# A change to a kernel

A Trainium2 kernel in raw Bass. Each change is traced through the code before it is run; then its result is given, and at the end why.

## The inputs

From the reference program:

~~~python
D_MODEL = 1024
BATCH = 1
SEQ = 1024
DEPTH = 1
DEC_BATCH = 8
DEC_SEQ = 4
PAST_LEN = 4096
PAGE_SIZE = 128
N_Q_HEADS = 8
N_KV_HEADS = 2
Q_PER_KV = N_Q_HEADS // N_KV_HEADS
HEAD_DIM = 64
ATTN_WIDTH = N_Q_HEADS * HEAD_DIM
KV_WIDTH = N_KV_HEADS * HEAD_DIM
CMP_BLOCK = 32
CMP_STRIDE = 16
CMP_RATIO = CMP_BLOCK // CMP_STRIDE
SLC_BLOCK = 64
N_SELECT = 16
WINDOW = 512
WIN_Q_BLOCK = 128
SLC_Q_BLOCK = 64
SSM_WIDTH = D_MODEL // 2
SSM_GROUP = 16
N_SSM_GROUPS = SSM_WIDTH // SSM_GROUP
SSM_STATE = 64
DT_MIN = 1e-3
DT_MAX = 1e-1
N_BUCKETS = 32
MAX_DISTANCE = 128
D_FF = 4 * D_MODEL
IN_SPLITS = (ATTN_WIDTH,) + (KV_WIDTH,) * 6 + (3 * N_Q_HEADS, SSM_WIDTH, D_MODEL, D_MODEL)
IN_WIDTH = sum(IN_SPLITS)
RMS_EPS = 1e-6
NEG_INF = -1e30
TINY = 1e-30
kernel_name = 'nsa_s5_parallel_hybrid_step'
~~~

The reference program's inputs, by name, type and shape:

~~~text
x_prompt: float32 [1, 1024, 1024]
x_sample: float32 [8, 4, 1024]
cache_k_cmp: float32 [1, 320, 128, 2, 64]
cache_v_cmp: float32 [1, 320, 128, 2, 64]
cache_k_slc: float32 [1, 320, 128, 2, 64]
cache_v_slc: float32 [1, 320, 128, 2, 64]
cache_k_win: float32 [1, 8, 512, 2, 64]
cache_v_win: float32 [1, 8, 512, 2, 64]
state_ssm_re: float32 [1, 8, 32, 64]
state_ssm_im: float32 [1, 8, 32, 64]
page_table: int32 [8, 32]
c_prompt: float32 [1, 1024]
c_sample: float32 [8, 1024]
rel_bias: float32 [32, 8]
w_ada: float32 [1, 1024, 6144]
b_ada: float32 [1, 6144]
g_norm_mix: float32 [1, 1024]
g_norm_mlp: float32 [1, 1024]
w_in: float32 [1, 1024, 3864]
cmp_pe: float32 [1, 2, 32, 64]
cmp_w1: float32 [1, 2, 32, 64, 64]
cmp_b1: float32 [1, 2, 64]
cmp_w2: float32 [1, 2, 64, 64]
ssm_lambda_re: float32 [1, 32, 64]
ssm_lambda_im: float32 [1, 32, 64]
ssm_log_dt: float32 [1, 32]
ssm_b_re: float32 [1, 32, 64, 16]
ssm_b_im: float32 [1, 32, 64, 16]
ssm_c_re: float32 [1, 32, 16, 64]
ssm_c_im: float32 [1, 32, 16, 64]
ssm_d: float32 [1, 512]
w_glu: float32 [1, 512, 512]
w_br_attn: float32 [1, 512, 1024]
w_br_ssm: float32 [1, 512, 1024]
w_out: float32 [1, 1024, 1024]
w_ff1: float32 [1, 1024, 4096]
w_ff2: float32 [1, 4096, 1024]
g_final: float32 [1024]
~~~

## The kernel

This version passes the check below. Parts that the changes do not touch are left out, as marked.

~~~python
from contextlib import ExitStack
import numpy as np
import concourse.bass as bass
from concourse import mybir
ALU = mybir.AluOpType
ACT = mybir.ActivationFunctionType
F32 = mybir.dt.float32
F32R = mybir.dt.float32r
I32 = mybir.dt.int32
U32 = mybir.dt.uint32
AXX = mybir.AxisListType.X
P = 128
D = 1024
KD = D // P
T = 1024
TB = T // P
NSEQ, TS = 8, 4
NS = NSEQ * TS
NT = T + NS
SL = NT // 3
HQ, G, R, HD = 8, 2, 4, 64
# ... lines 22 to 26 left out
WIN = 512
F = 4 * D
SSM = D // 2
SG, SI, SP = 32, 16, 64
LC = 8
# ... lines 32 to 39 left out
U0 = GN0 + 3 * HQ
# ... lines 41 to 46 left out
def load_wait(eng, sem, n):
    eng.wait_ge(sem, 16 * n)
def stage_semaphores(nc, c, stage):
    taken = []
    def give_back():
        nc.clear_and_free_semaphores(taken)
        nc.all_engine_barrier()
    def sem(name):
        taken.append(nc.alloc_semaphore(name=f"{name}_{stage}"))
# ... lines 56 to 237 stand in the diff
        sq = sb("sq", [P, 4, SL])
# ... lines 239 to 260 stand in the diff
                    act.wait_ge(summed, i - 3)
                act.activation(sq[:, i % 4, :], src[:, k, sl(s)], ACT.Square).then_inc(squared, 1)
            for s in range(3):
                act.wait_ge(summed, KD * (s + 1))
                act.activation(rstd[:, s, :], e.bank[s][:, 0:SL], ACT.Sqrt, bias=e.eps, scale=1.0 / D).then_inc(root, 1)
# ... lines 266 to 268 left out
        def _(pe):
            for i in range(NU):
                s, k = i // KD, i % KD
                pe.wait_ge(squared, i + 1)
# ... lines 273 to 283 stand in the diff
                dve.wait_ge(rstd_set, s + 1)
# ... lines 285 to 293 stand in the diff
                        dve.tensor_tensor(ds, ds, amp[:, k, 1:NC9].unsqueeze(2).to_broadcast([P, NSEQ, TS]), ALU.mult).then_inc(amp_set, 1)
# ... lines 295 to 306 stand in the diff
    MAGIC = float(1.5 * 2 ** 23)
    PI2 = float(np.nextafter(np.float32(TWO_PI), np.float32(0)))
    NP = 2 * LC + 1
    with ExitStack() as c:
        sb = lambda n, s, d=F32: c.enter_context(nc.sbuf_tensor(n, s, d))
        sem = stage_semaphores(nc, c, "ssm")
        U = sb("U", [P, SG, LC, SI])
        small = sb("small", [SI, SG * LC * SI])
        Us = small[0:NSEQ, :].rearrange("p (g k i) -> p g k i", g=SG, k=LC)
        hall = small[:, :].rearrange("p (g k i) -> p g k i", g=SG, k=LC)
# ... lines 317 to 325 stand in the diff
        Tm = big[:, 0:SG * P].rearrange("p (g k o) -> p g k o", g=SG, k=LC)
        zT = big[:, :].rearrange("p (q t) -> p q t", q=4)
        Fre = sb("Fre", [P, NJ, LC + 1, SI])
        Fim = sb("Fim", [P, NJ, LC + 1, SI])
        rtab = e.ossmT[:, :, :].rearrange("p q t -> p (q t)")
        Rre = rtab[:, 0:NJ * E1].rearrange("p (j n) -> p j n", j=NJ)
# ... lines 332 to 337 stand in the diff
        t1 = sb("t1", [P, H8, E1])
        Bre = sb("Bre", [P, NJ, SI])
# ... lines 340 to 360 left out
        mag = sb("mag", [P, NJ, NP])
# ... lines 362 to 368 stand in the diff
        block = c.enter_context(nc.Block())
        ident = e.ident
        NU = LC + TS
        NG3 = -(-SG // 3)
# ... lines 373 to 379 stand in the diff
            for b, s in ((Bre, e.b_re), (Bim, e.b_im)):
                sp.dma_start(b[:, :, :], s[0].rearrange("(j g) p i -> (g p) j i", g=2)).then_inc(S["s_b"], 16)
            for i, s in enumerate((e.c_re, e.c_im)):
                for q in range(4):
                    for d in range(2):
                        sp.dma_start(cdup[:, i, q, d, :], s[0, 8 * q:8 * q + 8].rearrange("g o p -> (g o) p")).then_inc(S["s_c"], 16)
            for i, s in enumerate((e.state_re, e.state_im)):
                sp.dma_start(x0row[:, i, :], s[0].rearrange("n (j g) p -> (n j) (g p)", g=2)).then_inc(S["s_x0"], 16)
            sp.dma_start(dT[:, :], e.ssm_d[0].rearrange("(g i) -> i g", i=SI), allow_slow_non_contiguous=True).then_inc(S["s_d"], 16)
            sp.wait_ge(S["s_hall"], 1)
# ... lines 390 to 403 stand in the diff
            def link(ins):
                n[0] += 1
                ins.then_inc(S["s_pchain"], 1)
# ... lines 407 to 415 left out
            while m < NCH:
                wrb = wr.unsqueeze(2).to_broadcast([P, NJ, m])
# ... lines 418 to 425 stand in the diff
                link(pool.tensor_tensor(bi, ar, wib, ALU.mult))
                link(pool.tensor_tensor(t2, ai, wrb, ALU.mult))
# ... lines 428 to 435 left out
            pool.sem_inc(S["s_r"], 1)
        @block.tensor
        def _(pe):
# ... lines 439 to 447 left out
            mm.then_inc(S["s_x0T"], 1)
            load_wait(pe, S["s_c"], 16)
            for i in range(2):
# ... lines 451 to 457 stand in the diff
                    pe.wait_ge(S["s_uc"], i - 1)
# ... lines 459 to 627 left out
        def _(dve):
# ... lines 629 to 682 left out
            dve.wait_ge(S["s_cT"], 1)
            for i in range(2):
                src = bank[3 + i][:, :].rearrange("p (j g o) -> p j g o", g=2, o=SI)
                for h in range(2):
# ... lines 687 to 693 stand in the diff
                q = LC + 1 + k
                link(tt(Gre[:, :, k, :], BBre[:, :, :], tG(pr, q, SI), ALU.mult))
# ... lines 696 to 710 left out
            load_wait(dve, S["s_d"], 1)
            link(tt(dI[:, :, :], dT[:, :].unsqueeze(2).to_broadcast([SI, SG, SI]),
                    ident[0:SI, 0:SI].unsqueeze(1).to_broadcast([SI, SG, SI]), ALU.mult))
# ... lines 714 to 719 stand in the diff
                link(dve.tensor_copy(M[:, :, :], mag[:, jj, LC].unsqueeze(2).to_broadcast([P, H8, E1])))
# ... lines 721 to 771 left out
        sb = lambda n, s, d=F32: c.enter_context(nc.sbuf_tensor(n, s, d))
        sem = stage_semaphores(nc, c, "proj")
# ... lines 774 to 778 left out
        block = c.enter_context(nc.Block())
        win = e.w_in[0].rearrange("(k p) n -> p k n", p=P)
        NQ = 3 * (R + 1)
        bank = e.bank
# ... lines 783 to 851 left out
        def _(act):
            for i in range(NQ):
                f, s = i // 3, i % 3
                act.wait_ge(s_q, i + 1)
                if f < R:
                    act.activation(e.qT[:, f, s * SL:(s + 1) * SL], bank[i % 4][:, 0:SL], ACT.Copy, scale=HD ** -0.5).then_inc(s_qc, 1)
                else:
                    act.activation(e.gates[:, s * SL:(s + 1) * SL], bank[i % 4][0:3 * HQ, 0:SL], ACT.Sigmoid).then_inc(s_qc, 1)
        @block.vector
        def _(dve):
            for i in range(2 * (TB + 1)):
                tb, h = i // 2, i % 2
                dve.wait_ge(s_kv, i + 1)
                dve.tensor_copy(kv[0:rows(tb), tb, h * 3 * KVW:(h + 1) * 3 * KVW], bank[4 + h][0:rows(tb), 0:3 * KVW]).then_inc(s_kvc, 1)
            for tb in range(TB + 1):
                n = rows(tb)
                dve.wait_ge(s_t, tb + 1)
                dve.tensor_copy(e.kT[:, :, tb * P:tb * P + n],
                                bank[6 + tb % 2][:, 0:2 * P].rearrange("p (c n) -> p c n", c=2)[:, :, 0:n]).then_inc(s_tc, 1)
def stage_tables(nc, e):
    with ExitStack() as c:
        sb = lambda n, s, d=F32: c.enter_context(nc.sbuf_tensor(n, s, d))
        sem = stage_semaphores(nc, c, "tab")
# ... lines 875 to 886 left out
        block = c.enter_context(nc.Block())
        bank = e.bank
# ... lines 889 to 955 left out
        def _(act):
            act.wait_ge(s_line, 2)
            act.activation(e.bc[:, :, :], bank[1][:, 0:16 * HQ].rearrange("p (c h) -> p h c", h=HQ), ACT.Copy).then_inc(s_bc, 1)
# ... lines 959 to 974 left out
def stage_compress(nc, e):
    NI = 2 + 2 * NSEQ
    NCK = [T // CHK] * 2 + [PAST // CHK] * (2 * NSEQ)
    NBT = [4] * 2 + [8] * (2 * NSEQ)
    first = [sum(NBT[:i]) for i in range(NI + 1)]
    with ExitStack() as c:
        sb = lambda n, s, d=F32: c.enter_context(nc.sbuf_tensor(n, s, d))
        sem = stage_semaphores(nc, c, "cmp")
# ... lines 983 to 992 left out
        block = c.enter_context(nc.Block())
        bank = e.bank
        rows = [x.rearrange("a b (c s) g d -> (a b c) (s g d)", s=CHK) for x in (e.cache_k_cmp, e.cache_v_cmp)]
        @block.sync
        def _(sp):
            for i, src in enumerate((e.p_k_cmp, e.p_v_cmp)):
                if i:
                    sp.wait_ge(s_tr, first[1])
                for g in range(G):
                    sp.dma_start(byg[0:64, 0, g, :, :], src[0, 0].rearrange("(c s) g d -> c s g d", s=CHK)[:, :, g, :]).then_inc(s_pl[i], 16)
        @block.gpsimd
        def _(pool):
            for i in range(2, NI):
                n, kv = (i - 2) // 2, i % 2
                if i >= 4:
                    pool.wait_ge(s_by, i - 3)
                for half in range(2):
                    col = 2 * n + half
                    pool.indirect_dma_start(raw[:, i % 2, half, :], None, rows[kv],
                                            bass.IndirectOffsetOnAxis(ap=e.rowidx[:, col:col + 1], axis=0)).then_inc(s_raw[i % 2], 16)
# ... lines 1013 to 1066 left out
        def hidden(act, i):
            C = NCK[i]
# ... lines 1069 to 1074 left out
        def _(act):
            for i in range(NI):
                C = NCK[i]
# ... lines 1078 to 1092 left out
        def _(dve):
# ... lines 1094 to 1102 left out
            def keep(i):
# ... lines 1104 to 1108 left out
                elif i == 1:
                    for g in range(G):
                        ins = dve.tensor_copy(e.vcp[:, 2 * g * HD:(2 * g + 1) * HD], o[0:C, g * HD:(g + 1) * HD])
                elif kv == 0:
                    ins = dve.tensor_copy(e.kcT[:, n, :], o[:, 0:C])
                else:
                    ins = dve.tensor_copy(e.vc[:, n, :, :], o[:, 0:2 * P].rearrange("p (h f) -> p h f", h=2))
                ins.then_inc(s_out, 1)
            for i in range(NI):
                C = NCK[i]
                if i >= 2:
                    regroup(i)
                for b in range(NBT[i]):
                    if (first[i] + b) % 2 == 1:
# ... lines 1123 to 1125 left out
                        src, dst = move(i, b)
# ... lines 1127 to 1137 left out
CMP, SLC, WND = range(3)
def prompt_units():
    for qb in range(TB):
        for r in range(R):
            for br in (CMP, WND, SLC):
                for g in range(G):
                    lo = 0 if br != WND else max(0, qb - WIN // P) * P
                    hi = 8 * qb + 7 if br == CMP else (qb + 1) * P
                    yield qb, r, br, g, lo, hi - lo
def stage_prompt(nc, e):
    U = list(prompt_units())
    NU = len(U)
# ... lines 1150 to 1153 left out
    with ExitStack() as c:
        sb = lambda n, s, d=F32: c.enter_context(nc.sbuf_tensor(n, s, d))
        sem = stage_semaphores(nc, c, "prompt")
# ... lines 1157 to 1159 left out
        nmax = sb("nmax", [P, 4])
# ... lines 1161 to 1168 stand in the diff
        def _(pe):
# ... lines 1170 to 1184 left out
            def turn(u):
# ... lines 1186 to 1195 left out
            def values(u):
                qb, r, br, _, lo, n = U[u]
                pe.wait_ge(s_pt, grp0[u + 1])
                if u % 6 == 1 and u >= 12:
                    pe.wait_ge(s_o, u // 6 - 1)
                for t in range(tiles[u]):
                    m = min(P, n - t * P)
                    for g in range(G):
                        va = 2 * g * HD
# ... lines 1205 to 1209 left out
            for u in range(NU + 4):
                if u < NU:
                    scores(u)
                if 2 <= u < NU + 2:
# ... lines 1214 to 1219 stand in the diff
                for y in range(ngrp[u]):
                    t0, t1 = 4 * y, min(4 * y + 4, tiles[u])
# ... lines 1222 to 1239 left out
        def _(dve):
            bias_n = [0]
            def bias(dst, src):
# ... lines 1243 to 1264 left out
            def scale(u):
# ... lines 1266 to 1278 left out
                dve.tensor_scalar(p, p, x, gT[:, qb, br * HQ + h:br * HQ + h + 1], ALU.mult, ALU.mult).then_inc(s_p, 1)
            def output(x):
# ... lines 1281 to 1286 stand in the diff
                if u >= 1:
# ... lines 1288 to 1294 stand in the diff
    W = PAST + NS
# ... lines 1296 to 1299 left out
    NTL = TSLC + 33
    with ExitStack() as c:
        sb = lambda n, s, d=F32: c.enter_context(nc.sbuf_tensor(n, s, d))
        sem = stage_semaphores(nc, c, "decode")
# ... lines 1304 to 1320 left out
        s_gs, s_gd, s_used, s_wused, s_vused, s_cs, s_cse, s_blk, s_sel, s_kt, s_ktc, s_ks, s_ksc, s_x, s_e, s_w, s_t, s_tc, s_pv, s_o = (
# ... lines 1322 to 1324 left out
        block = c.enter_context(nc.Block())
        bank = e.bank
# ... lines 1327 to 1347 left out
        def _(pool):
            for x in range(NBAT * 16):
                b, kv, m, half = x // 16, x // 8 % 2, x // 2 % 4, x % 2
                if x >= NR:
                    pool.wait_ge(s_used, x - NR + 1)
                col = 2 * (M * b + m) + half
                pool.indirect_dma_start(ring[:, x % NR].rearrange("p s x -> p (s x)"), None, rows[kv],
                                        bass.IndirectOffsetOnAxis(ap=e.rowidx[:, col:col + 1], axis=0)).then_inc(s_ring[x % NR], 16)
# ... lines 1356 to 1590 left out
        mm = pe.matmul(out, whi[:, kw, :], xhi(kx), start=False, stop=(i == n - 1))
# ... lines 1592 to 1594 left out
        sem = stage_semaphores(nc, c, "split")
        h_loaded, hi_set, lo_set = sem("h_loaded"), sem("hi_set"), sem("lo_set")
        block = c.enter_context(nc.Block())
        pairs = ((e.oT, e.ohi, e.olo), (e.ossmT, e.shi, e.slo))
        @block.sync
        def _(sp):
            sp.dma_start(e.mixT[:, :, :], e.h_keep).then_inc(h_loaded, 16)
            load_wait(sp, h_loaded, 1)
        @block.scalar
        def _(act):
            for raw, hi, _ in pairs:
                for k in range(4):
                    act.activation(hi[:, k, :], raw[:, k, :], ACT.Copy).then_inc(hi_set, 1)
        @block.vector
        def _(dve):
            for i, (raw, hi, lo) in enumerate(pairs):
                for k in range(4):
                    dve.wait_ge(hi_set, 4 * i + k + 1)
                    dve.tensor_tensor(lo[:, k, :], raw[:, k, :], hi[:, k, :], ALU.subtract).then_inc(lo_set, 1)
def stage_merge(nc, e):
    with ExitStack() as c:
        sb = lambda n, s, d=F32: c.enter_context(nc.sbuf_tensor(n, s, d))
        sem = stage_semaphores(nc, c, "merge")
        hhi, hlo = sb("hhi", [P, KD, NT], F32R), sb("hlo", [P, KD, NT], F32R)
        wraw, whi, wlo, w_loaded, w_hi, w_split, w_used = weight_slots(sb, sem, "_merge")
# ... lines 1620 to 1622 left out
        products, sigmoids, scaled, mixed = sem("products"), sem("sigmoids"), sem("scaled"), sem("mixed")
        block = c.enter_context(nc.Block())
        win = e.w_in[0].rearrange("(k p) n -> p k n", p=P)
        NLOAD = 3 * KD
        bank = e.bank
        sl = lambda s: slice(s * SL, (s + 1) * SL)
# ... lines 1629 to 1692 left out
        def _(pool):
            for x in range(NLOAD):
                split_weights_lo(pool, x, wraw, whi, wlo, w_hi, w_split)
# ... lines 1696 to 1717 left out
    ins = dve.scalar_tensor_tensor(out=e.xT[:, f, a:a + m], in0=psum[:, 0:m], scalar=gx[:, 0:1], in1=e.xT[:, f, a:a + m],
                                   op0=ALU.mult, op1=ALU.add)
# ... lines 1720 to 1724 left out
        ins = dve.tensor_tensor(e.xT[:, f, a + m:a + SL], e.xT[:, f, a + m:a + SL], tmp, ALU.add)
# ... lines 1726 to 1728 left out
        sb = lambda n, s, d=F32: c.enter_context(nc.sbuf_tensor(n, s, d))
        sem = stage_semaphores(nc, c, "out")
        mhi, mlo = sb("mhi", [P, KD, NT], F32R), sb("mlo", [P, KD, NT], F32R)
        wraw, whi, wlo, w_loaded, w_hi, w_split, w_used = weight_slots(sb, sem, "_out")
        tmp = sb("tmp", [P, NS])
        x_loaded, m_hi, m_split, products, added, chain = (sem(n) for n in ("x_loaded", "m_hi", "m_split", "products", "added", "chain"))
        block = c.enter_context(nc.Block())
        bank = e.bank
        sl = lambda s: slice(s * SL, (s + 1) * SL)
        @block.sync
        def _(sp):
            for x in range(KD):
                if x >= NRAW:
                    sp.wait_ge(w_split, x - NRAW + 1)
                sp.dma_start(wraw[:, x % NRAW], e.w_out[0].rearrange("(k p) n -> p k n", p=P)[:, :, x * P:(x + 1) * P])\
                  .then_inc(w_loaded[x % NRAW], 16)
                if x == 0:
                    sp.dma_start(e.xT[:, :, :], e.x_keep).then_inc(x_loaded, 16)
# ... lines 1747 to 1761 left out
        def _(act):
            for s in range(3):
                act.activation(mhi[:, :, sl(s)], e.mixT[:, :, sl(s)], ACT.Copy).then_inc(m_hi, 1)
                if s == 0:
                    split_weights_hi(act, 0, wraw, whi, w_loaded, w_hi, w_used)
            for x in range(1, KD):
                split_weights_hi(act, x, wraw, whi, w_loaded, w_hi, w_used)
        @block.gpsimd
        def _(pool):
            for x in range(KD):
                split_weights_lo(pool, x, wraw, whi, wlo, w_hi, w_split)
# ... lines 1773 to 1784 left out
def stage_mlp(nc, e):
    FH = WK
    NQ = F // P // FH
    with ExitStack() as c:
        sb = lambda n, s, d=F32: c.enter_context(nc.sbuf_tensor(n, s, d))
        sem = stage_semaphores(nc, c, "mlp")
        ahi, alo = sb("ahi", [P, FH, NT], F32R), sb("alo", [P, FH, NT], F32R)
        wraw, whi, wlo, w_loaded, w_hi, w_split, w_used = weight_slots(sb, sem, "_mlp")
        sq = sb("sqr", [P, 3, SL])
        tmp = sb("tmp2", [P, NS])
        ups, relus, squares, a_hi, a_split, downs, added, chain = (sem(n) for n in ("ups", "relus", "squares", "a_hi", "a_split", "downs", "added", "chain"))
        block = c.enter_context(nc.Block())
        bank = e.bank
# ... lines 1798 to 1800 left out
        sl = lambda s: slice(s * SL, (s + 1) * SL)
        loads = NQ * (FH + KD)
        @block.sync
        def _(sp):
            for x in range(loads):
                q, l = divmod(x, FH + KD)
                if x >= NRAW:
                    sp.wait_ge(w_split, x - NRAW + 1)
                a = (q * FH + l) * P
                src = w1[:, :, a:a + P] if l < FH else w2[:, q * FH:(q + 1) * FH, (l - FH) * P:(l - FH + 1) * P]
                sp.dma_start(wraw[:, x % NRAW], src).then_inc(w_loaded[x % NRAW], 16)
# ... lines 1812 to 1839 left out
            def hi(u):
                act.wait_ge(squares, u + 1)
                if u % NU1 == 0 and u:
                    act.wait_ge(downs, u // NU1 * NU2)
                act.activation(ahi[:, u % NU1 // 3, sl(u % 3)], sq[:, u % 3, :], ACT.Copy).then_inc(a_hi, 1)
# ... lines 1845 to 1861 left out
        def _(pool):
            for x in range(loads):
                split_weights_lo(pool, x, wraw, whi, wlo, w_hi, w_split)
# ... lines 1865 to 1886 left out
def stage_store(nc, e):
    with ExitStack() as c:
        sb = lambda n, s, d=F32: c.enter_context(nc.sbuf_tensor(n, s, d))
        sem = stage_semaphores(nc, c, "store")
        yrow = sb("yrow", [P, 3, D])
        s_t, s_tc = sem("s_t"), sem("s_tc")
        block = c.enter_context(nc.Block())
        rows = lambda tb: P if tb < TB else NS
        bank = e.bank
# ... lines 1896 to 1907 left out
        def _(act):
            for u in range(2 * (TB + 1)):
                tb, h = u // 2, u % 2
                n = rows(tb)
                act.wait_ge(s_t, u + 1)
                if h == 0 and tb >= 3:
                    load_wait(act, e.y_stored[tb % 3], tb // 3)
                act.activation(yrow[0:n, tb % 3, h * 512:(h + 1) * 512], bank[u % 4][0:n, :], ACT.Copy).then_inc(s_tc, 1)
        @block.sync
        def _(sp):
            for tb in range(TB + 1):
                n = rows(tb)
                sp.wait_ge(s_tc, 2 * tb + 2)
                dst = e.y_prompt[0, tb * P:(tb + 1) * P, :] if tb < TB else e.y_sample.rearrange("n t d -> (n t) d")
                sp.dma_start(dst, yrow[0:n, tb % 3, :]).then_inc(e.y_stored[tb % 3], 16)
            for i in range(3):
                load_wait(sp, e.y_stored[i], 3)
def stages(nc, e):
    kept, mix, parts, late, last = (ExitStack() for _ in range(5))
# ... lines 1927 to 1938 stand in the diff
        e.qT = sb("qT", [P, R, NT])
# ... lines 1940 to 1945 left out
    with outer:
        with attn:
# ... lines 1948 to 1965 left out
            e.oT = outer.enter_context(nc.sbuf_tensor("oT", [P, R, NT], F32, side="right"))
# ... lines 1967 to 1975 left out
    with late:
        e.xT = last.enter_context(nc.sbuf_tensor("xT_late", [P, KD, NT], F32, side="right"))
# ... lines 1978 to 1996 stand in the diff
     e.state_re, e.state_im, e.page_table, e.c_prompt, e.c_sample, e.rel_bias, e.w_ada, e.b_ada, g_mix, g_mlp, e.w_in,
     e.cmp_pe, e.cmp_w1, e.cmp_b1, e.cmp_w2, e.lam_re, e.lam_im, e.log_dt, e.b_re, e.b_im, e.c_re, e.c_im, e.ssm_d,
     e.w_glu, e.w_br_attn, e.w_br_ssm, e.w_out, e.w_ff1, e.w_ff2, g_final, e.consts_in, e.onehot_in) = ins
# ... lines 2000 to 2004 left out
    with ExitStack() as c:
        sb = lambda n, s, d=F32: c.enter_context(nc.sbuf_tensor(n, s, d))
        e.ps = c.enter_context(nc.psum_tensor("ps", [P, 8 * 512], F32))
# ... lines 2008 to 2013 stand in the diff
        e.ones = e.consts[:, C_ONES:C_ONES + P]
        e.eps = e.consts[:, C_EPS:C_EPS + 1]
        e.winmask = e.consts[:, C_WINM:C_WINM + P]
        e.sumr = e.consts[:, C_SUMR:C_SUMR + P]
# ... lines 2018 to 2024 stand in the diff
def plan_consts():
# ... lines 2026 to 2082 left out
~~~

## The check

Each version is built for the chip and then run in the instruction-level simulator with its race detector on. The run must end, and the outputs must be finite and agree with the reference within bounds. A version can fail by a data race, a semaphore race, a deadlock, NaN or inf, wrong values, a read of memory that it has not written, or a refusal by the build. The simulator fills memory that was never written with NaN and refuses most reads of bytes that still belong to an earlier tile. The race detector takes semaphore waits and drains, with what follows from them, as order. Queue order serves between TensorE's matmuls and transposes, except in the row-tile case below; on another engine it does not order a compute instruction's write after an earlier compute instruction's read, whatever the distance. It also counts as data races, when nothing orders them, two engines on one PSUM bank and 32-partition quadrant, reads included; two matmuls from different row tiles of one tiling mode into one bank and quadrant; and two Pool instructions in which different Q7 cores both read or both write the same 16 partitions, the cores being counted from each operand's start partition. A wait on an engine's compute instruction covers its earlier compute instructions. Most reads of SBUF or PSUM bytes last written under another tensor's name are refused, padding included.

## Change 1, to the kernel above

~~~diff
--- before.py
+++ after.py
@@ -56,182 +56,101 @@
         return taken[-1]
     c.callback(give_back)
     return sem
+NC9 = 1 + NSEQ
+ADA_EARLY = 2 * KD
+def ada_products(pe, out, w, scT):
+    for k in range(KD):
+        mm = pe.matmul(out, w[:, k, :], scT[:, k, :], start=(k == 0), stop=(k == KD - 1))
+    return mm
 def stage_inputs(nc, e):
-    NC9 = 1 + NSEQ
+    NBLK = ADA_EARLY // 4
     with ExitStack() as c:
         sb = lambda n, s, d=F32: c.enter_context(nc.sbuf_tensor(n, s, d))
         sem = stage_semaphores(nc, c, "in")
         xrow = sb("xrow", [P, 3, D])
         crow = sb("crow", [NC9, D])
         srow = sb("srow", [NC9, D])
-        scT = sb("scT", [P, KD, NC9])
         vrow = sb("vrow", [3 * KD, P])
-        brow = sb("brow", [1, 6 * D])
-        one9 = sb("one9", [1, NC9])
-        wada = sb("wada", [P, 2, KD, 512])
-        modrow = sb("modrow", [NC9, 2, 512])
-        s_const, s_cond, s_vec, s_bada = sem("s_const"), sem("s_cond"), sem("s_vec"), sem("s_bada")
-        s_x = [sem(f"s_x{i}") for i in range(3)]
-        s_wada = [sem(f"s_wada{i}") for i in range(2)]
-        s_silu, s_one, s_cT, s_cTc, s_vT, s_vTc = (sem(n) for n in ("s_silu", "s_one", "s_cT", "s_cTc", "s_vT", "s_vTc"))
-        s_xT, s_xTc, s_mod, s_modc, s_mT, s_mTc = (sem(n) for n in ("s_xT", "s_xTc", "s_mod", "s_modc", "s_mT", "s_mTc"))
+        brow = sb("brow", [6 * KD, P])
+        wada = sb("wada", [P, NBLK, KD, 512])
+        const_loaded, cond_loaded, vec_loaded, bias_loaded = sem("const_loaded"), sem("cond_loaded"), sem("vec_loaded"), sem("bias_loaded")
+        x_loaded = [sem(f"x_loaded{i}") for i in range(3)]
+        w_loaded = [sem(f"w_loaded{i}") for i in range(NBLK)]
+        silu_done, cond_turned, cond_kept, vec_turned, vec_kept, x_turned, x_kept, mod_done, mod_kept = (sem(n) for n in (
+            "silu_done", "cond_turned", "cond_kept", "vec_turned", "vec_kept", "x_turned", "x_kept", "mod_done", "mod_kept"))
         block = c.enter_context(nc.Block())
         wview = e.w_ada[0].rearrange("(k p) n -> p k n", p=P)
-        NBLK = 6 * D // 512
         def tokens(tb):
             return P if tb < TB else NS
         @block.sync
         def _(sp):
-            sp.dma_start(crow[0:1, :], e.c_prompt).then_inc(s_cond, 16)
-            sp.dma_start(crow[1:NC9, :], e.c_sample).then_inc(s_cond, 16)
-            sp.dma_start(e.consts[:, :], e.consts_in).then_inc(s_const, 16)
-            sp.dma_start(brow[:, :], e.b_ada).then_inc(s_bada, 16)
+            sp.dma_start(crow[0:1, :], e.c_prompt).then_inc(cond_loaded, 16)
+            sp.dma_start(crow[1:NC9, :], e.c_sample).then_inc(cond_loaded, 16)
+            sp.dma_start(e.consts[:, :], e.consts_in).then_inc(const_loaded, 16)
+            sp.dma_start(brow[:, :], e.b_ada.rearrange("a (k p) -> (a k) p", p=P)).then_inc(bias_loaded, 16)
             for i in range(NBLK):
-                if i >= 2:
-                    sp.wait_ge(s_mod, i - 1)
-                sp.dma_start(wada[:, i % 2], wview[:, :, i * 512:(i + 1) * 512]).then_inc(s_wada[i % 2], 16)
-        @block.gpsimd
-        def _(pool):
-            pool.memset(one9[:, :], 1.0).then_inc(s_one, 1)
+                sp.dma_start(wada[:, i], wview[:, :, i * 512:(i + 1) * 512]).then_inc(w_loaded[i], 16)
+            sp.dma_start(e.wu[:, :, :], e.w_in[0].rearrange("(k p) n -> p k n", p=P)[:, :, U0:U0 + SSM]).then_inc(e.wu_loaded, 16)
         @block.scalar
         def _(act):
             for i, g in enumerate((e.g_norm_mix, e.g_norm_mlp, e.g_final)):
-                act.dma_start(vrow[i * KD:(i + 1) * KD, :], g).then_inc(s_vec, 16)
+                act.dma_start(vrow[i * KD:(i + 1) * KD, :], g).then_inc(vec_loaded, 16)
             for tb in range(TB + 1):
                 if tb >= 3:
-                    act.wait_ge(s_xT, 2 * (tb - 2))
+                    act.wait_ge(x_turned, 2 * (tb - 2))
                 n = tokens(tb)
                 src = e.x_prompt[0, tb * P:(tb + 1) * P, :] if tb < TB else e.x_sample.rearrange("n t d -> (n t) d")
-                act.dma_start(xrow[0:n, tb % 3, :], src).then_inc(s_x[tb % 3], 16)
+                act.dma_start(xrow[0:n, tb % 3, :], src).then_inc(x_loaded[tb % 3], 16)
                 if tb == 2:
-                    load_wait(act, s_cond, 2)
-                    act.activation(srow[:, :], crow[:, :], ACT.Silu).then_inc(s_silu, 1)
+                    load_wait(act, cond_loaded, 2)
+                    act.activation(srow[:, :], crow[:, :], ACT.Silu).then_inc(silu_done, 1)
         @block.tensor
         def _(pe):
-            load_wait(pe, s_const, 1)
-            pe.wait_ge(s_silu, 1)
+            load_wait(pe, const_loaded, 1)
+            pe.wait_ge(silu_done, 1)
             for k in range(KD):
                 mm = pe.transpose(e.bank[0][:, k * NC9:(k + 1) * NC9], srow[:, k * P:(k + 1) * P], e.ident[0:NC9, 0:NC9])
-            mm.then_inc(s_cT, 1)
-            load_wait(pe, s_vec, 3)
-            pe.transpose(e.bank[1][:, 0:3 * KD], vrow[:, :], e.ident[0:3 * KD, 0:3 * KD]).then_inc(s_vT, 1)
+            mm.then_inc(cond_turned, 1)
+            load_wait(pe, vec_loaded, 3)
+            load_wait(pe, bias_loaded, 1)
+            pe.transpose(e.bank[1][:, 0:3 * KD], vrow[:, :], e.ident[0:3 * KD, 0:3 * KD])
+            pe.transpose(e.bank[1][:, 3 * KD:9 * KD], brow[:, :], e.ident[0:6 * KD, 0:6 * KD]).then_inc(vec_turned, 1)
             for tb in range(TB + 1):
                 n = tokens(tb)
-                load_wait(pe, s_x[tb % 3], tb // 3 + 1)
+                load_wait(pe, x_loaded[tb % 3], tb // 3 + 1)
                 for h in range(2):
                     j = 2 * tb + h
                     if j >= 2:
-                        pe.wait_ge(s_xTc, j - 1)
+                        pe.wait_ge(x_kept, j - 1)
                     for k in range(4):
                         kk = 4 * h + k
                         mm = pe.transpose(e.bank[2 + h][:, k * P:k * P + n], xrow[0:n, tb % 3, kk * P:(kk + 1) * P],
                                           e.ident[0:n, 0:n])
-                    mm.then_inc(s_xT, 1)
-            pe.wait_ge(s_cTc, 1)
-            pe.wait_ge(s_one, 1)
-            load_wait(pe, s_bada, 1)
-            def turn(i):
-                pe.wait_ge(s_modc, i + 1)
-                if i >= 2:
-                    pe.wait_ge(s_mTc, i - 1)
+                    mm.then_inc(x_turned, 1)
+            pe.wait_ge(cond_kept, 1)
+            for i in range(NBLK):
+                load_wait(pe, w_loaded[i], 1)
                 for q in range(4):
-                    mm = pe.transpose(e.bank[6 + i % 2][:, q * NC9:(q + 1) * NC9], modrow[:, i % 2, q * P:(q + 1) * P],
-                                      e.ident[0:NC9, 0:NC9])
-                mm.then_inc(s_mT, 1)
-            for i in range(NBLK):
-                load_wait(pe, s_wada[i % 2], i // 2 + 1)
-                if i >= 2:
-                    pe.wait_ge(s_modc, i - 1)
-                out = e.bank[4 + i % 2][0:NC9, :]
-                for k in range(KD):
-                    pe.matmul(out, scT[:, k, :], wada[:, i % 2, k, :], start=(k == 0), stop=False)
-                pe.matmul(out, one9[:, :], brow[:, i * 512:(i + 1) * 512], start=False, stop=True).then_inc(s_mod, 1)
-                if i >= 1:
-                    turn(i - 1)
-            turn(NBLK - 1)
+                    f = 4 * i + q
+                    mm = ada_products(pe, e.bank[4][:, f * NC9:(f + 1) * NC9], wada[:, i, :, q * P:(q + 1) * P], e.scT)
+                mm.then_inc(mod_done, 1)
         @block.vector
         def _(dve):
-            dve.wait_ge(s_cT, 1)
-            dve.tensor_copy(scT[:, :, :], e.bank[0][:, 0:KD * NC9].rearrange("p (k n) -> p k n", k=KD)).then_inc(s_cTc, 1)
-            dve.wait_ge(s_vT, 1)
-            dve.tensor_copy(e.vec[:, :], e.bank[1][:, 0:3 * KD]).then_inc(s_vTc, 1)
+            dve.wait_ge(cond_turned, 1)
+            dve.tensor_copy(e.scT[:, :, :], e.bank[0][:, 0:KD * NC9].rearrange("p (k n) -> p k n", k=KD)).then_inc(cond_kept, 1)
+            dve.wait_ge(vec_turned, 1)
+            dve.tensor_copy(e.vec[:, :], e.bank[1][:, 0:9 * KD]).then_inc(vec_kept, 1)
             for tb in range(TB + 1):
                 n = tokens(tb)
                 for h in range(2):
-                    dve.wait_ge(s_xT, 2 * tb + h + 1)
+                    dve.wait_ge(x_turned, 2 * tb + h + 1)
                     dve.tensor_copy(e.xT[:, 4 * h:4 * h + 4, tb * P:tb * P + n],
-                                    e.bank[2 + h][:, :].rearrange("p (k n) -> p k n", k=4)[:, :, 0:n]).then_inc(s_xTc, 1)
-            def keep(i):
-                dve.wait_ge(s_mT, i + 1)
-                dve.tensor_copy(e.mod[:, 4 * i:4 * i + 4, :],
-                                e.bank[6 + i % 2][:, 0:4 * NC9].rearrange("p (q n) -> p q n", q=4)).then_inc(s_mTc, 1)
-            for i in range(NBLK):
-                dve.wait_ge(s_mod, i + 1)
-                if i >= 2:
-                    dve.wait_ge(s_mT, i - 1)
-                dve.tensor_copy(modrow[:, i % 2, :], e.bank[4 + i % 2][0:NC9, :]).then_inc(s_modc, 1)
-                if i >= 1:
-                    keep(i - 1)
-            keep(NBLK - 1)
-def stage_norm(nc, e, tag, src, dst, gain, shift=None, scale=None):
-    NC9 = 1 + NSEQ
-    with ExitStack() as c:
-        sb = lambda n, s, d=F32: c.enter_context(nc.sbuf_tensor(n + tag, s, d))
-        sem = stage_semaphores(nc, c, "norm" + tag)
-        sq = sb("sq", [P, 4, SL])
-        rstd = sb("rstd", [P, NT])
-        amp = sb("amp", [P, KD, NC9])
-        s_sq, s_ssq, s_sqrt, s_amp, s_r, s_n, s_h = (sem(n) for n in ("s_sq", "s_ssq", "s_sqrt", "s_amp", "s_r", "s_n", "s_h"))
-        block = c.enter_context(nc.Block())
-        NU = 3 * KD
-        @block.scalar
-        def _(act):
-            for i in range(NU):
-                s, k = i // KD, i % KD
-                if i >= 4:
-                    act.wait_ge(s_ssq, i - 3)
-                act.activation(sq[:, i % 4, :], src[:, k, s * SL:(s + 1) * SL], ACT.Square).then_inc(s_sq, 1)
-            act.wait_ge(s_ssq, NU)
-            for s in range(3):
-                act.activation(rstd[:, s * SL:(s + 1) * SL], e.bank[s][:, 0:SL], ACT.Sqrt, bias=e.eps, scale=1.0 / D)\
-                   .then_inc(s_sqrt, 1)
-        @block.tensor
-        def _(pe):
-            for i in range(NU):
-                s, k = i // KD, i % KD
-                pe.wait_ge(s_sq, i + 1)
-                pe.matmul(e.bank[s][:, 0:SL], e.ones[:, :], sq[:, i % 4, :], start=(k == 0), stop=(k == KD - 1))\
-                  .then_inc(s_ssq, 1)
-        @block.vector
-        def _(dve):
-            g = e.vec[:, gain * KD:(gain + 1) * KD]
-            if scale is not None:
-                dve.tensor_scalar(amp[:, :, :], e.mod[:, scale * KD:(scale + 1) * KD, :], 1.0, None, ALU.add).then_inc(s_amp, 1)
-                dve.wait_ge(s_amp, 1)
-                dve.tensor_tensor(amp[:, :, :], amp[:, :, :], g.unsqueeze(2).to_broadcast([P, KD, NC9]), ALU.mult)\
-                   .then_inc(s_amp, 1)
-            for s in range(3):
-                dve.wait_ge(s_sqrt, s + 1)
-                dve.reciprocal(rstd[:, s * SL:(s + 1) * SL], rstd[:, s * SL:(s + 1) * SL]).then_inc(s_r, 1)
-            dve.wait_ge(s_r, 3)
-            if scale is not None:
-                dve.wait_ge(s_amp, 2)
-            for k in range(KD):
-                dve.tensor_tensor(dst[:, k, :], src[:, k, :], rstd[:, :], ALU.mult).then_inc(s_n, 1)
-                dve.wait_ge(s_n, k + 1)
-                if scale is None:
-                    dve.tensor_scalar(dst[:, k, :], dst[:, k, :], g[:, k:k + 1], None, ALU.mult).then_inc(s_h, 1)
-                    continue
-                dve.tensor_scalar(dst[:, k, 0:T], dst[:, k, 0:T], amp[:, k, 0:1], e.mod[:, shift * KD + k, 0:1],
-                                  ALU.mult, ALU.add).then_inc(s_h, 1)
-                ds = dst[:, k, T:NT].rearrange("p (n t) -> p n t", t=TS)
-                dve.tensor_tensor(ds, ds, amp[:, k, 1:NC9].unsqueeze(2).to_broadcast([P, NSEQ, TS]), ALU.mult)\
-                   .then_inc(s_h, 1)
-                dve.wait_ge(s_h, 3 * k + 2)
-                dve.tensor_tensor(ds, ds, e.mod[:, shift * KD + k, 1:NC9].unsqueeze(2).to_broadcast([P, NSEQ, TS]),
-                                  ALU.add).then_inc(s_h, 1)
-def stage_norm_split(nc, e, tag, src, gain, shift, scale):
-    NC9 = 1 + NSEQ
+                                    e.bank[2 + h][:, :].rearrange("p (k n) -> p k n", k=4)[:, :, 0:n]).then_inc(x_kept, 1)
+            dve.wait_ge(vec_kept, 1)
+            dve.wait_ge(mod_done, NBLK)
+            dve.tensor_tensor(e.mod[:, 0:ADA_EARLY, :], e.bank[4][:, 0:ADA_EARLY * NC9].rearrange("p (f n) -> p f n", n=NC9),
+                              e.vec[:, 3 * KD:3 * KD + ADA_EARLY].unsqueeze(2).to_broadcast([P, ADA_EARLY, NC9]), ALU.add).then_inc(mod_kept, 1)
+def stage_norm(nc, e, tag, src, gain, shift=None, scale=None, dst=None, keep=None):
     with ExitStack() as c:
         sb = lambda n, s, d=F32: c.enter_context(nc.sbuf_tensor(n + tag, s, d))
         sem = stage_semaphores(nc, c, "norm" + tag)
@@ -239,22 +158,33 @@
         rstd = sb("rstd", [P, 3, SL])
         amp = sb("amp", [P, KD, NC9])
         hn = sb("hn", [P, 4, SL])
-        squared, summed, root, amp_set, rstd_set, scaled, moved, hi_set, lo_set = (sem(n) for n in (
-            "squared", "summed", "root", "amp_set", "rstd_set", "scaled", "moved", "hi_set", "lo_set"))
+        squared, summed, root, amp_set, rstd_set, scaled, moved, hi_set, lo_set, src_kept = (sem(n) for n in (
+            "squared", "summed", "root", "amp_set", "rstd_set", "scaled", "moved", "hi_set", "lo_set", "src_kept"))
         block = c.enter_context(nc.Block())
         NU = 3 * KD
         sl = lambda s: slice(s * SL, (s + 1) * SL)
         M = T - 2 * SL
+        freed = moved if dst is not None else lo_set
+        if keep is not None:
+            @block.sync
+            def _(sp):
+                sp.dma_start(keep, src[:, :, :]).then_inc(src_kept, 16)
+                load_wait(sp, src_kept, 1)
         @block.scalar
         def _(act):
             def modulate(i):
                 s, k = i // KD, i % KD
                 act.wait_ge(scaled, i + 1)
+                h = hn[:, i % 4, :]
+                out = h if dst is None else dst[:, k, sl(s)]
+                if scale is None:
+                    act.activation(out, h, ACT.Copy, scale=e.vec[:, gain * KD + k:gain * KD + k + 1]).then_inc(moved, 1)
+                    return
                 m = SL if s < 2 else M
-                act.activation(hn[:, i % 4, 0:m], hn[:, i % 4, 0:m], ACT.Identity, bias=e.mod[:, shift * KD + k, 0:1], scale=amp[:, k, 0:1])\
-                   .then_inc(moved, 1)
-                act.wait_ge(moved, i + 1)
-                act.activation(e.hhi[:, k, sl(s)], hn[:, i % 4, :], ACT.Copy).then_inc(hi_set, 1)
+                ins = act.activation(out[:, 0:m], h[:, 0:m], ACT.Identity, bias=e.mod[:, shift * KD + k, 0:1], scale=amp[:, k, 0:1])
+                if s == 2 and dst is not None:
+                    ins = act.activation(out[:, m:SL], h[:, m:SL], ACT.Copy)
+                ins.then_inc(moved, 1)
             for i in range(NU):
                 s, k = i // KD, i % KD
                 if i >= 4:
@@ -273,11 +203,15 @@
                 pe.matmul(e.bank[s][:, 0:SL], e.ones[:, :], sq[:, i % 4, :], start=(k == 0), stop=(k == KD - 1)).then_inc(summed, 1)
         @block.vector
         def _(dve):
-            g = e.vec[:, gain * KD:(gain + 1) * KD]
-            dve.tensor_scalar(amp[:, :, :], e.mod[:, scale * KD:(scale + 1) * KD, :], 1.0, None, ALU.add).then_inc(amp_set, 1)
-            dve.wait_ge(amp_set, 1)
-            dve.tensor_tensor(amp[:, :, :], amp[:, :, :], g.unsqueeze(2).to_broadcast([P, KD, NC9]), ALU.mult).then_inc(amp_set, 1)
-            dve.wait_ge(amp_set, 2)
+            def hi(i):
+                dve.wait_ge(moved, i + 1)
+                dve.tensor_copy(e.hhi[:, i % KD, sl(i // KD)], hn[:, i % 4, :]).then_inc(hi_set, 1)
+            if scale is not None:
+                g = e.vec[:, gain * KD:(gain + 1) * KD]
+                dve.tensor_scalar(amp[:, :, :], e.mod[:, scale * KD:(scale + 1) * KD, :], 1.0, None, ALU.add).then_inc(amp_set, 1)
+                dve.wait_ge(amp_set, 1)
+                dve.tensor_tensor(amp[:, :, :], amp[:, :, :], g.unsqueeze(2).to_broadcast([P, KD, NC9]), ALU.mult).then_inc(amp_set, 1)
+                dve.wait_ge(amp_set, 2)
             for s in range(3):
                 dve.wait_ge(root, s + 1)
                 dve.reciprocal(rstd[:, s, :], rstd[:, s, :]).then_inc(rstd_set, 1)
@@ -285,9 +219,9 @@
                 for k in range(KD):
                     i = s * KD + k
                     if i >= 4:
-                        dve.wait_ge(lo_set, i - 3)
+                        dve.wait_ge(freed, i - 3)
                     ins = dve.tensor_tensor(hn[:, i % 4, :], src[:, k, sl(s)], rstd[:, s, :], ALU.mult)
-                    if s == 2:
+                    if s == 2 and scale is not None:
                         ds = hn[:, i % 4, M:SL].rearrange("p (n t) -> p n t", t=TS)
                         ins.then_inc(amp_set, 1)
                         dve.wait_ge(amp_set, 3 + 2 * k)
@@ -295,12 +229,18 @@
                         dve.wait_ge(amp_set, 4 + 2 * k)
                         ins = dve.tensor_tensor(ds, ds, e.mod[:, shift * KD + k, 1:NC9].unsqueeze(2).to_broadcast([P, NSEQ, TS]), ALU.add)
                     ins.then_inc(scaled, 1)
-        @block.gpsimd
-        def _(pool):
-            for i in range(NU):
-                s, k = i // KD, i % KD
-                pool.wait_ge(hi_set, i + 1)
-                pool.tensor_tensor(e.hlo[:, k, sl(s)], hn[:, i % 4, :], e.hhi[:, k, sl(s)], ALU.subtract).then_inc(lo_set, 1)
+                    if dst is None and i >= 2:
+                        hi(i - 2)
+            if dst is None:
+                hi(NU - 2)
+                hi(NU - 1)
+        if dst is None:
+            @block.gpsimd
+            def _(pool):
+                for i in range(NU):
+                    s, k = i // KD, i % KD
+                    pool.wait_ge(hi_set, i + 1)
+                    pool.tensor_tensor(e.hlo[:, k, sl(s)], hn[:, i % 4, :], e.hhi[:, k, sl(s)], ALU.subtract).then_inc(lo_set, 1)
 NJ = SG // 2
 E1 = NCH + 1
 def stage_ssm(nc, e):
@@ -317,9 +257,7 @@
         Y = U[:, :, :, :].rearrange("p g k i -> p (g k i)").rearrange("p (k g i) -> p k g i", k=LC, g=SG)
         Ys = small[0:NSEQ, 0:SG * TS * SI].rearrange("p (k g i) -> p k g i", g=SG, k=TS)
         UT = sb("UT", [P, SG, NCH + NSEQ])
-        wu = sb("wu", [P, KD, SSM])
-        Gre = wu[:, 0:4, :].rearrange("p a (b k i) -> p (a b) k i", b=4, k=LC)
-        Gim = wu[:, 4:8, :].rearrange("p a (b k i) -> p (a b) k i", b=4, k=LC)
+        wu = e.wu
         wglu = wu[:, 0:4, :]
         big = sb("big", [P, 4 * NT])
         ET = big[:, 0:2 * NJ * P].rearrange("p (c j m) -> p c j m", c=2, j=NJ)
@@ -332,6 +270,8 @@
         Rim = rtab[:, NJ * E1:2 * NJ * E1].rearrange("p (j n) -> p j n", j=NJ)
         Sre = sb("Sre", [P, NJ, E1])
         Sim = sb("Sim", [P, NJ, E1])
+        Gre, Gim = (m[:, :, :].rearrange("p j n -> p (j n)")[:, 0:NJ * LC * SI].rearrange("p (j k i) -> p j k i", k=LC, i=SI)
+                    for m in (Sre, Sim))
         H8 = NJ // 2
         M = sb("M", [P, H8, E1])
         t0 = sb("t0", [P, H8, E1])
@@ -362,7 +302,7 @@
         pw = sb("pw", [P, 2, NJ, NP])
         finrow = sb("finrow", [P, 4, P])
         x0row = finrow[:, 0:2, :]
-        names = ("s_wu s_lam s_ldt s_b s_c s_x0 s_d s_glu s_ut s_um s_uc s_uT s_uTc s_zero s_lamT s_dt s_x0T s_cT s_exp"
+        names = ("s_keep s_lam s_ldt s_b s_c s_x0 s_d s_glu s_ut s_um s_uc s_uT s_uTc s_zero s_lamT s_dt s_x0T s_cT s_exp"
                  " s_mag s_trig s_ptr s_gT s_gTc s_h s_hc s_tm s_et s_bu s_sc s_y s_yc s_ys s_fin s_finc s_zT s_zTc"
                  " s_gl s_sig s_glc s_r s_pchain s_dchain s_ready s_ask s_ttz s_hz s_trot s_setr s_bs s_hall").split()
         S = {n: sem(n) for n in names}
@@ -373,7 +313,6 @@
         bank = e.bank
         @block.sync
         def _(sp):
-            sp.dma_start(wu[:, :, :], e.w_in[0].rearrange("(k p) n -> p k n", p=P)[:, :, U0:U0 + SSM]).then_inc(S["s_wu"], 16)
             for i, l in enumerate((e.lam_re, e.lam_im)):
                 sp.dma_start(lamrow[:, i, :], l[0].rearrange("(j g) p -> j (g p)", g=2)).then_inc(S["s_lam"], 16)
             sp.dma_start(ldt[:, :], e.log_dt).then_inc(S["s_ldt"], 16)
@@ -390,14 +329,16 @@
             sp.wait_ge(S["s_ttz"], 1)
             for k in range(LC):
                 sp.dma_start(Tm[SI * k:SI * (k + 1), :, k:LC, :], hall[:, :, 0:LC - k, :]).then_inc(S["s_tm"], 16)
-            sp.wait_ge(S["s_gT"], 8)
+            sp.wait_ge(S["s_um"], NU)
             sp.dma_start(wglu, e.w_glu[0].rearrange("(k p) n -> p k n", p=P)).then_inc(S["s_glu"], 16)
             sp.wait_ge(S["s_finc"], 1)
             for i, o in enumerate((e.p_re, e.p_im)):
                 sp.dma_start(o[0, 0].rearrange("(j g) p -> j (g p)", g=2), finrow[0:NJ, i, :]).then_inc(e.states_stored, 16)
             for i, o in enumerate((e.s_re, e.s_im)):
                 sp.dma_start(o[0].rearrange("n (j g) p -> (n j) (g p)", g=2), finrow[:, 2 + i, :]).then_inc(e.states_stored, 16)
+            sp.dma_start(e.h_keep, e.hT[:, :, :]).then_inc(S["s_keep"], 16)
             load_wait(sp, e.states_stored, 4)
+            load_wait(sp, S["s_keep"], 1)
         @block.gpsimd
         def _(pool):
             n = [0]
@@ -418,8 +359,7 @@
                 wib = wi.unsqueeze(2).to_broadcast([P, NJ, m])
                 ar, ai = Rre[:, :, 1:1 + m], Rim[:, :, 1:1 + m]
                 br, bi = Rre[:, :, 1 + m:1 + 2 * m], Rim[:, :, 1 + m:1 + 2 * m]
-                tt = Sre[:, :, 0:m]
-                t2 = Sim[:, :, 0:m]
+                tt, t2 = (a[:, :, :].rearrange("p j n -> p (j n)")[:, 0:NJ * m].rearrange("p (j n) -> p j n", j=NJ) for a in (M, t1))
                 link(pool.tensor_tensor(br, ar, wrb, ALU.mult))
                 link(pool.tensor_tensor(tt, ai, wib, ALU.mult))
                 link(pool.tensor_tensor(br, br, tt, ALU.subtract))
@@ -451,7 +391,7 @@
                 for q in range(4):
                     mm = pe.transpose(bank[3 + i][:, q * P:(q + 1) * P], cdup[:, i, q, :, :].rearrange("p d s -> p (d s)"), ident[:, :])
             mm.then_inc(S["s_cT"], 1)
-            load_wait(pe, S["s_wu"], 1)
+            load_wait(pe, e.wu_loaded, 1)
             for i in range(NU):
                 m = P if i < LC else NSEQ
                 if i >= 2:
@@ -687,7 +627,6 @@
                     link(dve.tensor_copy(CT[64 * h:64 * h + 64, i, :, :], src[64 * h:64 * h + 64, :, h, :]))
             dve.wait_ge(S["s_x0T"], 1)
             link(dve.tensor_copy(x0[:, :, :, :], bank[2][:, 0:2 * P].rearrange("p (c n j) -> p c n j", c=2, n=NSEQ)))
-            dve.wait_ge(S["s_um"], NU)
             tG = lambda a, k, s: a[:, :, k].unsqueeze(2).to_broadcast([P, NJ, s])
             tg = t0[:, :, :].rearrange("p j n -> p (j n)")[:, 0:NJ * SI].rearrange("p (j i) -> p j i", i=SI)
             for k in range(LC):
@@ -714,6 +653,7 @@
             dve.wait_ge(S["s_hc"], 8)
             tt(hall[:, :, 0, :], hall[:, :, 0, :], dI[:, :, :], ALU.add).then_inc(S["s_hall"], 1)
             dve.wait_ge(S["s_r"], 1)
+            dve.wait_ge(S["s_gT"], 8)
             for half in range(2):
                 j0 = half * H8
                 jj = slice(j0, j0 + H8)
@@ -1161,8 +1101,20 @@
         rsum = sb("rsum", [P, 4])
         s_g, s_gc, s_s, s_bias, s_max, s_e, s_sum, s_rc, s_p, s_t, s_pt, s_pv, s_o = (sem(n) for n in (
             "s_g", "s_gc", "s_s", "s_bias", "s_max", "s_e", "s_sum", "s_rc", "s_p", "s_t", "s_pt", "s_pv", "s_o"))
+        NADA = 6 * KD - ADA_EARLY
+        assert NADA == NU // 6
+        wada = sb("wada_late", [P, 3, KD, P])
+        ada_loaded, ada_done, ada_kept = [sem(f"ada_loaded{i}") for i in range(3)], sem("ada_done"), sem("ada_kept")
+        ada_out = lambda j: bank[7 - j % 2][:, 2 * P:2 * P + NC9]
         block = c.enter_context(nc.Block())
         bank, ps = e.bank, e.ps
+        @block.sync
+        def _(sp):
+            for j in range(NADA):
+                if j >= 3:
+                    sp.wait_ge(ada_done, j - 2)
+                a = (ADA_EARLY + j) * P
+                sp.dma_start(wada[:, j % 3], e.w_ada[0].rearrange("(k p) n -> p k n", p=P)[:, :, a:a + P]).then_inc(ada_loaded[j % 3], 16)
         score = lambda u: ps[:, 1024 * (u % 2):1024 * (u % 2) + U[u][5]]
         outp = lambda u: bank[6 + (u // 6) % 2]
         @block.tensor
@@ -1214,6 +1166,12 @@
                     turn(u - 2)
                 if u % 2 == 0 and u >= 4:
                     values(u - 3)
+                    if (u - 3) % 6 == 3:
+                        j = (u - 3) // 6
+                        load_wait(pe, ada_loaded[j % 3], j // 3 + 1)
+                        if j >= 2:
+                            pe.wait_ge(ada_kept, j - 1)
+                        ada_products(pe, ada_out(j), wada[:, j % 3], e.scT).then_inc(ada_done, 1)
         @block.scalar
         def _(act):
             def copies(u):
@@ -1281,6 +1239,10 @@
                 qb, r = U[6 * x][0], U[6 * x][1]
                 dve.wait_ge(s_pv, 6 * x + 6)
                 dve.tensor_copy(e.oT[:, r, qb * P:(qb + 1) * P], outp(6 * x)[:, 0:P]).then_inc(s_o, 1)
+            def modulation(j):
+                dve.wait_ge(ada_done, j + 1)
+                f = ADA_EARLY + j
+                dve.tensor_scalar(e.mod[:, f, :], ada_out(j), e.vec[:, 3 * KD + f:3 * KD + f + 1], None, ALU.add).then_inc(ada_kept, 1)
             for u in range(NU + 1):
                 if u < NU:
                     maxima(u)
@@ -1288,7 +1250,9 @@
                     scale(u - 1)
                 if u % 6 == 3 and u >= 9:
                     output(u // 6 - 1)
+                    modulation(u // 6 - 1)
             output(NU // 6 - 1)
+            modulation(NU // 6 - 1)
 def stage_decode(nc, e):
     NR = 6
     NBAT, M = 2, 4
@@ -1927,12 +1891,13 @@
     e.ossmT = kept.enter_context(nc.sbuf_tensor("ossmT", [P, SSM // P, NT], F32, side="right"))
     with nc.sbuf_tensor("hT", [P, KD, NT], F32, side="right") as hT:
         e.hT = hT
-        with nc.sbuf_tensor("xT", [P, KD, NT], F32, side="right") as xT:
-            e.xT = xT
-            stage_inputs(nc, e)
-            stage_norm(nc, e, "_mix", e.xT, e.hT, 0, shift=0, scale=1)
-            stage_keep(nc, e)
-        stage_ssm(nc, e)
+        with nc.sbuf_tensor("wu", [P, KD, SSM], F32, side="right") as wu:
+            e.wu = wu
+            with nc.sbuf_tensor("xT", [P, KD, NT], F32, side="right") as xT:
+                e.xT = xT
+                stage_inputs(nc, e)
+                stage_norm(nc, e, "_mix", e.xT, 0, shift=0, scale=1, dst=e.hT, keep=e.x_keep)
+            stage_ssm(nc, e)
         outer = ExitStack()
         attn = ExitStack()
         sb = lambda n, s, d=F32: attn.enter_context(nc.sbuf_tensor(n, s, d))
@@ -1978,19 +1943,12 @@
         stage_out(nc, e)
     with last:
         with nc.sbuf_tensor("hhi_mlp", [P, KD, NT], F32R) as e.hhi, nc.sbuf_tensor("hlo_mlp", [P, KD, NT], F32R) as e.hlo:
-            stage_norm_split(nc, e, "_mlp", e.xT, 1, shift=3, scale=4)
+            stage_norm(nc, e, "_mlp", e.xT, 1, shift=3, scale=4)
             stage_mlp(nc, e)
         with nc.sbuf_tensor("yT", [P, KD, NT], F32) as yT:
             e.hT = yT
-            stage_norm(nc, e, "_fin", e.xT, e.hT, 2)
+            stage_norm(nc, e, "_fin", e.xT, 2, dst=e.hT)
             stage_store(nc, e)
-def stage_keep(nc, e):
-    with nc.semaphore("s_keep") as s, nc.Block() as block:
-        @block.sync
-        def _(sp):
-            sp.dma_start(e.x_keep, e.xT[:, :, :]).then_inc(s, 16)
-            sp.dma_start(e.h_keep, e.hT[:, :, :]).then_inc(s, 16)
-            sp.wait_ge(s, 32)
 def build(nc, ins, outs):
     e = Env()
     (e.x_prompt, e.x_sample, e.cache_k_cmp, e.cache_v_cmp, e.cache_k_slc, e.cache_v_slc, e.cache_k_win, e.cache_v_win,
@@ -2008,6 +1966,7 @@
         e.bank = [e.ps[:, 512 * i:512 * (i + 1)] for i in range(8)]
         sem = lambda n: c.enter_context(nc.semaphore(n))
         e.states_stored, e.caches_stored = sem("states_stored"), sem("caches_stored")
+        e.wu_loaded = sem("wu_loaded")
         e.y_stored = [sem(f"y_stored{i}") for i in range(3)]
         e.consts = sb("consts", [P, NCONST])
         e.ident = e.consts[:, C_IDENT:C_IDENT + P]
@@ -2018,7 +1977,8 @@
         e.winhead = e.consts[:, C_WINH:C_WINH + TS]
         e.cmprow = e.consts[:, C_CROW:C_CROW + 1]
         e.mod = sb("mod", [P, 6 * KD, 1 + NSEQ])
-        e.vec = sb("vec", [P, 3 * KD])
+        e.vec = sb("vec", [P, 9 * KD])
+        e.scT = sb("scT", [P, KD, NC9])
         e.h_keep = nc.dram_tensor("h_keep", (P, KD, NT), F32, kind="Internal").ap()
         e.x_keep = nc.dram_tensor("x_keep", (P, KD, NT), F32, kind="Internal").ap()
         stages(nc, e)
~~~

### Trace

1. Hunks in order.
- `stage_inputs`: early modulation straight into `bank[4]`, `NBLK` = 4; `brow` [48,128] turned into `bank[1]`; `e.scT`, `e.vec`; the `e.wu` load on `e.wu_loaded`.
- `stage_norm` merged: `dst`, `keep`, `freed`, `src_kept`; `modulate` writes `out`; `hi` moves to VectorE.
- `stage_ssm`: `wu = e.wu`; `Gre`, `Gim` alias `Sre`, `Sim`; Pool scratch moves to `M`, `t1`; `s_glu` load waits `s_um`; `h_keep` store; the VectorE `s_um` wait goes, an `s_gT` wait comes.
- `stages`, `build`: `wu` scope, `stage_keep` removed, `vec` [P,72], `scT`.

2. `stage_inputs`, PSUM groups. f runs 0..15 with columns 9f..9f+9 of `bank[4]`, ending at 144. Each group of eight matmuls closes before the next `start`. The Trainium skill (PSUM — Partial Sum Buffer) states that a first matmul clears bits over the bank and leaves data, so finished columns survive. VectorE reads only after `dve.wait_ge(mod_done, NBLK)`, with one PSUM input. `bank[1]` gets columns 0:24 and 24:72 by two transposes, and `vec_turned` sits on the second. `dve.wait_ge(vec_kept, 1)` orders the bias read. Bias of f is `vec` column 24+f, which is `brow` row f. The `wu` load has no wait in this stage; its wait is `load_wait(pe, e.wu_loaded, 1)` on a kernel-wide semaphore, and `wu` outlives the stage.

3. `stage_norm`, `dst` given. Is slot `hn[i % 4]` rewritten too early? At i=4 VectorE waits `moved >= 1`, which ScalarE raises on the last read of slot 0; at i=23 it waits for 20. For s=2, `M` = 1024 − 704 = 320: Identity writes 0:320, Copy writes 320:352, and the increment is on the Copy, which covers the earlier one. `amp` reaches ScalarE through `amp_set` 2 and then `scaled`. For `_fin`, `scale is None`, and a Copy activation carries the pointer `scale=e.vec[:, gain * KD + k:...]`. The Trainium skill (ScalarE activation tables: per-element evaluation and per-set limits) mentions special operand handling for Copy, without saying what it refuses. That build risk stays open.

4. `stage_norm`, `dst is None`. Order on VectorE: mult 0, 1, 2, `hi(0)`, mult 3, `hi(1)`, then mult 4 waits `lo_set >= 1`, which needs `hi_set >= 1` from `hi(0)`, already issued. Mult 23 needs `lo_set >= 20`, hence `hi(19)`, issued after mult 21. No cycle forms. `hi` waits `moved`, and Pool waits `hi_set`. A VectorE copy now writes float32r `e.hhi`; the Trainium skill does not say whether VectorE rounds as ScalarE does, but `hlo` is computed from the written value. The `keep` store reads `xT` beside other readers only, and `load_wait(sp, src_kept, 1)` ends it.

5. `stage_ssm`, sizes. `NCH` is left out; T/LC gives 128, so E1 = 129. `Gre` needs 16·8·16 = 2048 of 2064 columns. Pool's scratch needs NJ·m, at most 1024 for m=64, of H8·E1 = 1032. Both fit.

6. `stage_ssm`, aliases. Pool formerly used `Sre`, `Sim`; it now uses `M`, `t1`, so VectorE's `Gre` writes do not meet it. The VectorE write `tensor_copy(M...)` follows `dve.wait_ge(S["s_r"], 1)`. `s_r` is a bare `pool.sem_inc`; whether a chain wait precedes it is in left-out lines. `dve.wait_ge(S["s_gT"], 8)` is the count that formerly guarded the `wglu` overwrite of `Gre`, and now guards `Sre`. `wglu` now overwrites `wu` after `s_um >= NU`; by its name that counts the `wu` matmuls, whose lines are left out.

7. The removed `dve.wait_ge(S["s_um"], NU)`. It kept `Gre` writes behind TensorE's reads of `wu`, no longer an alias. Did it also order a PSUM bank or `t1` use between VectorE, TensorE and Pool? The `h_keep` store reads `hT`, written a stage earlier, and `load_wait(sp, S["s_keep"], 1)` completes it.

8. `stage_prompt`, counts. NU = 8·4·3·2 = 192, NU//6 = 32 = 48 − 16, so the assert holds. `bank` in `ada_out` is bound before any call. TensorE issues ada j when u−3 = 6j+3, u = 6j+6, even; the last, j=31, falls at u=192 < 196. Slot reuse: load j=3 waits `ada_done >= 1`; j=31 waits for 29. Each slot has its own semaphore, waited at j//3+1.

9. Banks. Output group x uses `bank[6 + x % 2]` through `values(6x+1)`, `values(6x+3)`, `values(6x+5)` at u = 6x+4, 6x+6, 6x+8. `ada_out(j)` is `bank[7 - j % 2]`, the bank of groups j−1 and j+1. Four pairs of different engines need order.

10. Ada j writes against `output(j-1)` reading the same bank. `values(6j+1)` runs earlier with `if u % 6 == 1 and u >= 12: pe.wait_ge(s_o, u // 6 - 1)`, which gives `s_o >= j-1`, that is outputs 0..j−2 only. `pe.wait_ge(ada_kept, j - 1)` covers modulations 0..j−2. On VectorE at step u = 6j+3, `scale(6j+2)` comes first, then `output(j-1)`, `modulation(j-1)`, then at u = 6j+4 `scale(6j+3)`. Before ada j TensorE has run `values(6j+3)` and `turn(6j+4)`. `values(6j+3)` waits `s_pt >= grp0[6j+4]`, the ScalarE copies of unit 6j+3's turned probabilities. Those need `turn(6j+3)`, which consumes `p` after `scale(6j+3)` raises `s_p`; that wait is in left-out lines 1186 to 1195, but the data flow requires it. `scale(6j+3)` is a VectorE instruction later than `output(j-1)`, and a wait on it covers the earlier ones. For j=1: `output(0)` at step 9, `scale(9)` at step 10, ada 1 at u=12 after `values(9)`. The pair is ordered.

11. Group j+1's writes against `modulation(j)` reading that bank. `modulation(j)` sits at VectorE step 6j+9, after `scale(6j+8)` and `output(j)`. The first write to the bank by group j+1 is `values(6j+7)` at u = 6j+10. Its waits: `s_o >= j`, covering `output(j-1)` at step 6j+3; `s_pt` for unit 6j+7, covering `scale(6j+7)` at step 6j+8. `turn(6j+8)` in the same trip covers `scale(6j+8)`, at step 6j+9 but before `modulation(j)`. `scores(6j+10)` reuses the score slot of unit 6j+8, freed by the exponent after `maxima(6j+8)`, step 6j+8; the lines of `scores` are left out. `ada_kept >= j+1` is waited only at ada j+2, u = 6j+18.

12. By numbers, j=0: ada 0 writes `bank[7]` columns 256:265 at u=6. `modulation(0)` reads them at step 9, after `output(0)`, which needs `s_pv >= 6` from `values(5)` at u=8. `values(7)` at u=10 writes `bank[7]` on all quadrants, with no `s_o` wait since 7 < 12. No printed wait puts `modulation(0)` before it. In the other direction, `modulation(0)` waits only `ada_done >= 1` and `s_pv >= 6`, both earlier than `values(7)`. The columns differ, but the check counts two engines on one bank and quadrant as a race. The same gap repeats for j=1..30.

13. Weighing. Steps 2, 4, 5, 8 and 10 close. A build refusal of the pointer-scale Copy, or of space with `wu` beside `xT`, would come first but is only possible. Step 7 is undecided. Step 12 shows an unordered TensorE write and VectorE read on `bank[7]`, missing order on every schedule unless the unprinted `scores` waits happen to reach past step 9. The forecast is a PSUM bank race in `stage_prompt`.

Verdict before the run: it fails with a data race (chance of passing: 22 in 100).

### Result

The version failed with a data race.

~~~text
PsumBankConflict: PSUM bank conflict (core 0): PE WRITE(ps) and the earlier DVE READ(ps) both use PSUM bank 7, partitions 0-31, and nothing orders them: the earlier instruction is DVE instruction #500 and engine PE is only synchronized with DVE instructions through #498.
Prior Instruction I-8943 : DVE TensorScalarPtr wait:S[ada_done_prompt]>=1 out=[dt.float32@mod_set+144:[[432, 128], [1, 9]]] in=[dt.float32@ps_set+3840:[[4096, 128], [1, 9]], dt.float32@vec_set+40:[[72, 128], [1, 1]]] op0=AluOpType.add reverse0=False op1=AluOpType.bypass reverse1=False apply_transpose=False is_tensor_scalar_addr=False is_scalar_tensor_tensor=False is_tensor_tensor_scan=False negate_second_output=False  update:S[ada_kept_prompt]++1
Current Instruction I-4908 :  PE Matmult wait:S[s_pt_prompt]>=8 out=[dt.float32@ps_set+3584:[[4096, 64], [1, 128]]] in=[dt.float32@pt_set+2048:[[4096, 7], [1, 128]], dt.float32@vcp_set:[[192, 7], [1, 64]]] start_tensor_calc=True stop_tensor_calc=False tile_size=(32, 64) tile_position=(0, 0)  update:S[s_pv_prompt]++1
~~~

## Trying a fix

Steps 11 and 12 found this fault: DVE instruction #500, at `ps_set+3840`, is `modulation(0)`; the PE write at `ps_set+3584`, waiting `s_pt_prompt>=8`, is `values(7)`; #498 ends the cover. Before group x >= 1 writes, TensorE must wait for `ada_kept >= x`; there `modulation(x-1)` has everything it needs.

~~~diff
--- before.py
+++ after.py
@@ -1149,4 +1149,6 @@
                 qb, r, br, _, lo, n = U[u]
                 pe.wait_ge(s_pt, grp0[u + 1])
+                if u % 6 == 1 and u >= 6:
+                    pe.wait_ge(ada_kept, u // 6)
                 if u % 6 == 1 and u >= 12:
                     pe.wait_ge(s_o, u // 6 - 1)
~~~

Each group from the second on now starts after the modulation read of its bank. At `values(6j+7)`, u = 6j+10, TensorE has issued ada j, `values(6j+5)` and `turn(6j+8)`, so VectorE can reach `modulation(j)` at step 6j+9 and no cycle forms. The last wait, at `values(187)`, asks for 31. What remains is a fault in a later stage that the race hid, such as the merged `_mlp` and `_fin` norms; that is the smaller chance. Chance of passing: 85 in 100.

The patched version passed the check.

The run confirms that waiting on `ada_kept` closes the race, and the later stages pass too; the patched version was not run on a chip. The patch cures the fault with real order. Since `modulation(j)` follows `output(j)`, group j+1 also waits for `output(j)` on the other bank, and that overlap is given up. The older `s_o` and `ada_kept` waits are now implied. That no cycle forms rested partly on left-out lines.

## Why change 1 failed

The rule is in the message and in the Trainium skill (PSUM — Partial Sum Buffer): two engines on one bank and quadrant collide even at disjoint columns. If they overlap on a chip, an error is raised and the read can return wrong data. Before the change, `output` was the only printed reader of these banks, and `pe.wait_ge(s_o, u // 6 - 1)` was enough.

The trace in hindsight. Steps 11 and 12 decided it, and both hold.

Left-out lines carried step 5 (`NCH`), steps 6 and 7, and step 10's closure through `turn`. In the patched version step 10's pair also has a printed order: `values(6j+1)` waits for `ada_kept >= j`, which follows `output(j-1)`, and ada j is issued later. Whether that was needed is not run. The failing run reported the gap for j = 0; its repeat for j = 1..30 is not run.

Settled: the build accepted the pointer-scale Copy and the space, and the unprinted `scores` waits do not reach `modulation(0)`. The patched version keeps step 7's removal of the `s_um` wait and step 4's float32r copy, so neither is a fault under the check.

To carry over. When a new result is placed in spare columns of a PSUM bank that another loop already rotates through, check that the loop's next matmul into that bank and the reader's quadrants is ordered after the new read, by a wait on the reader's semaphore or on something that follows the read. A wait only before the next write of those same columns comes too late.
